# Row-mean kernel with a hand-written closing sequence: ordering the final store behind the ScalarE sums

A Trainium2 kernel in Tile, reviewed for correctness before it was run.

## The reference

~~~python
import numpy as np
def setup_inputs():
    batch, seq, dim = 32, 512, 1024
    return {
        "x": np.random.randn(batch, seq, dim).astype(np.float32),
        "divisor": float(dim),
    }
def reference(x: np.ndarray, divisor: float) -> np.ndarray:
    return (np.sum(x, axis=-1) / divisor).astype(np.float32)
import numpy as _np_drawn
_drawn = setup_inputs
def setup_inputs():
    _np_drawn.random.seed(247205658)
    return _drawn()
~~~

## The kernel before

This version failed with a data race:

~~~text
RaceCondition: Single-core race (core 0)
READ(fin_74) without proper synchronization with prior op WRITE(fin_74) which is Activation instruction #13, but this READ is only synchronized with Activation instructions through #12. The current op is SDMA packets on HWDGE queue of Activation (qActDynamicHW) engines 0,1,2,3,4,5,6,7,8,9,10,11,12,13,14,15 (#0 on engine 0).
Prior Instruction I-137 : ACT Activation wait:S[Activation_49]>=9 out=[dt.float32@junk_136_set:[[1024, 128], [1, 1024]], dt.float32@fin_74_set+8:[[16, 128], [1, 1]]] in=[dt.float32@t_123_set+8192:[[14336, 128], [1, 1024]], 0, 0.0009765625, 0] func=ActivationFunctionType.Copy  update:S[Activation_49]++1
Current Instruction I-155 : ACT DMACopy wait:S[landed]>=1 out=[dt.float32@out_0_dram_set+2017:[[113, 128], [1, 16]]] in=[dt.float32@fin_74_set:[[16, 128], [1, 16]]] queue=qActDynamicHW mode=Copy oob_is_err=True cce_op=AluOpType.bypass single_packet=False ant_dge_precooked=True  update:S[landed]+=16
~~~

~~~python
import copy
import dataclasses
from contextlib import ExitStack
import concourse.bass as bass
import concourse.tile as tile
from concourse import bass_utils, mybir
from concourse._compat import with_exitstack
F32 = mybir.dt.float32
ADD = mybir.AluOpType.add
COPY = mybir.ActivationFunctionType.Copy
AX = mybir.AxisListType.X
SP = mybir.EngineType.SP
DVE = mybir.EngineType.DVE
POOL = mybir.EngineType.Pool
ACT = mybir.EngineType.Activation
def start_loads_at_once(nc):
    first, body = nc.main_func.blocks[0], nc.main_func.blocks[1]
    loads = []
    for i in body.instructions:
        if i.engine == SP:
            if type(i).__name__ != "InstDMACopy" or (i.sync_info and i.sync_info.on_wait):
                break
            loads.append(i)
    names = {i.name for i in loads}
    assert names
    body.instructions = [i for i in body.instructions if i.name not in names]
    at = next(
        k for k, i in enumerate(first.instructions) if i.engine == SP and type(i).__name__ == "InstDrain"
    )
    first.instructions = first.instructions[:at] + loads + first.instructions[at:]
def with_sync(i, on_wait=None, on_update=None):
    s = i.sync_info or mybir.SyncInfo(on_wait=(), on_update=())
    return copy.replace(
        i,
        sync_info=mybir.SyncInfo(
            on_wait=s.on_wait if on_wait is None else on_wait,
            on_update=s.on_update if on_update is None else on_update,
        ),
    )
def latest_wait_first(nc):
    def rank(i, w):
        own = {"DVE": "DVE_", "Activation": "Activation_", "SP": "DVE_", "Pool": "DVE_"}
        if w.ant_name.startswith("DMAHW") and i.engine != SP:
            return 0
        return 1 if w.ant_name.startswith(own.get(str(i.engine).split(".")[-1], "?")) else 2
    for block in nc.main_func.blocks[1:2]:
        block.instructions = [
            with_sync(i, on_wait=tuple(sorted(i.sync_info.on_wait, key=lambda w: rank(i, w))))
            if i.sync_info and len(i.sync_info.on_wait) > 1
            else i
            for i in block.instructions
        ]
def close_while_storing(nc, landed):
    body, end = nc.main_func.blocks[1], nc.main_func.blocks[-1]
    own = dict(sync_type="semaphore", id=landed.num, ant_name=landed.name)
    def update(mode, value):
        return (mybir.SyncUpdate(update_mode=mode, update_value=value, **own),)
    (store,) = [i for i in body.instructions if i.engine == ACT and type(i).__name__ == "InstDMACopy"]
    (lane,) = store.sync_info.on_update
    (done,) = [w for w in store.sync_info.on_wait if w.ant_name.startswith("DVE_")]
    result = [i for i in body.instructions if i.engine == DVE and i.sync_info and i.sync_info.on_update][-1]
    (count,) = result.sync_info.on_update
    assert (count.id, count.update_mode, count.update_value) == (done.id, "sem-inc", 1)
    drain, *rest = end.instructions
    assert drain.engine == SP and type(drain).__name__ == "InstDrain"
    needs = {w.id: w for w in drain.sync_info.on_wait}
    assert needs[lane.id].wait_value > lane.update_value
    needs[lane.id] = dataclasses.replace(
        needs[lane.id], wait_value=needs[lane.id].wait_value - lane.update_value
    )
    assert needs[done.id].wait_value == done.wait_value
    needs[done.id] = dataclasses.replace(done, wait_value=done.wait_value - 1)
    last = nc.sync.wait_ge(landed, 17).ins
    assert nc.main_func.blocks[-1].instructions[-1].name == last.name
    (clear,) = [i for i in rest if getattr(i, "op_name", "") == "EVENT_SEMAPHORE_RANGE_CLEAR"]
    body.instructions = [
        with_sync(i, on_update=update("sem-inc", 1)) if i.name == result.name else i
        for i in body.instructions
        if i.name != store.name
    ]
    issued = dataclasses.replace(done, id=landed.num, ant_name=landed.name, wait_value=1)
    stores = {
        u.id
        for i in body.instructions
        if i.engine == SP and type(i).__name__ == "InstDMACopy" and "out_" in str(i.outs[0])
        for u in i.sync_info.on_update
    }
    before = [w for w in needs.values() if w.id not in stores]
    after = [w for w in needs.values() if w.id in stores]
    issued_too = nc.sync.wait_ge(landed, 1).ins
    waits = [nc.sync.wait_ge(landed, 1).ins for _ in range(len(before) + len(after))]
    waits = [with_sync(i, on_wait=(w,), on_update=()) for i, w in zip(waits, before + after)]
    end.instructions = [
        *waits[: len(before)],
        with_sync(store, on_wait=(issued,), on_update=update("sem-add-imm", 16)),
        issued_too,
        *waits[len(before) :],
        copy.replace(clear, engine=SP),
        with_sync(last, on_update=update("sem-sub-imm", 17)),
    ]
@with_exitstack
def kernel_body(
    ctx: ExitStack,
    tc: tile.TileContext,
    x: bass.AP,
    divisor: float,
    out: bass.AP,
):
    nc = tc.nc
    landed = nc.alloc_semaphore("landed")
    nc.at_finalize(start_loads_at_once)
    nc.at_finalize(latest_wait_first)
    nc.at_finalize(lambda nc: close_while_storing(nc, landed))
    xf = x.flatten_outer_dims()
    N, D = xf.shape
    P = nc.NUM_PARTITIONS
    scale = 1.0 / float(divisor)
    J = N // P
    assert J * P == N
    F, L = 15, 16
    M = J - F - L
    W = M + L
    x_first = bass.AP(tensor=x.tensor, offset=0, ap=[[F * D, P], [D, F], [1, D]])
    x_main = bass.AP(tensor=x.tensor, offset=P * F * D, ap=[[W * D, P], [D, M], [1, D]])
    x_last = bass.AP(tensor=x.tensor, offset=P * F * D + M * D, ap=[[W * D, P], [D, L], [1, D]])
    o_first = bass.AP(tensor=out.tensor, offset=0, ap=[[F, P], [1, F]])
    o_main = bass.AP(tensor=out.tensor, offset=P * F, ap=[[W, P], [1, M]])
    o_last = bass.AP(tensor=out.tensor, offset=P * F + M, ap=[[W, P], [1, L]])
    first = [(2, 0), (13, 0)]
    main = [(14, 0)] * 5 + [(14, 4), (13, 5)]
    last = [(9, 4), (4, 2), (2, 1)]
    assert sum(n for n, _ in first) == F
    assert sum(n for n, _ in main) == M and sum(n for n, _ in last) == L - 1
    pad = ctx.enter_context(tc.tile_pool(name="pad", bufs=1))
    pad.tile([P, 224], F32, name="pad")
    bulk = ctx.enter_context(tc.tile_pool(name="bulk", bufs=3))
    one = ctx.enter_context(tc.tile_pool(name="one", bufs=1))
    psum = ctx.enter_context(tc.tile_pool(name="junk", bufs=4, space=bass.MemoryType.PSUM))
    c = 512
    t4 = one.tile([P, 4, D], F32, name="t4")
    t2 = one.tile([P, 2, D], F32, name="t2")
    pa = one.tile([P, 768], F32, name="pa")[:, :c]
    pb = one.tile([P, D - c + 16], F32, name="pb")[:, : D - c + 2]
    res0 = one.tile([P, F], F32, name="res0")
    res = one.tile([P, M], F32, name="res")
    fin = one.tile([P, L], F32, name="fin")
    nc.gpsimd.memset(pb[:, D - c :], 0.0)
    def load(dst, src):
        tc.keep_in_program_order(nc.sync.dma_start(out=dst, in_=src))
    def act_sum(dst, src, by=1.0):
        junk = psum.tile([P, D], F32, name="junk")
        nc.scalar.activation(junk, src, COPY, scale=by, accum_out=dst)
    def dve_mean(dst, src, by=scale):
        h = src.shape[-1] // 2
        nc.vector.tensor_tensor_reduce(
            out=src[:, :h], in0=src[:, :h], in1=src[:, h:], scale=by, scalar=0.0,
            op0=ADD, op1=ADD, accum_out=dst,
        )
    for loads, src, dst in ((first, x_first, res0), (main, x_main, res)):
        j = 0
        for rows, on_act in loads:
            t = bulk.tile([P, 14, D], F32, name="t")
            load(t[:, :rows, :], src[:, j : j + rows, :])
            d = rows - on_act
            for i in range(d, rows):
                act_sum(dst[:, j + i : j + i + 1], t[:, i, :])
            nc.vector.reduce_sum(out=dst[:, j : j + d], in_=t[:, :d, :], axis=AX)
            j += rows
        nc.gpsimd.tensor_scalar_mul(out=dst, in0=dst, scalar1=scale)
    j = 0
    for rows, on_act in last:
        t = bulk.tile([P, 14, D], F32, name="t")[:, :rows, :] if rows > 4 else t4 if rows == 4 else t2
        load(t, x_last[:, j : j + rows, :])
        d = rows - on_act
        for i in range(rows):
            if i < d:
                dve_mean(fin[:, j + i : j + i + 1], t[:, i, :])
            else:
                act_sum(fin[:, j + i : j + i + 1], t[:, i, :], by=scale)
        j += rows
    load(pa, x_last[:, j, :c])
    load(pb[:, : D - c], x_last[:, j, c:])
    tc.keep_in_program_order(nc.sync.dma_start(out=o_first, in_=res0))
    tc.keep_in_program_order(nc.sync.dma_start(out=o_main, in_=res))
    dve_mean(pb[:, D - c : D - c + 1], pa, by=1.0)
    dve_mean(fin[:, j:], pb)
    tc.keep_in_program_order(nc.scalar.dma_start(out=o_last, in_=fin))
_INS = ['x', 'divisor']
_OUTS = [((32, 512), 'float32')]
_NUMBERS = {'divisor': 1024.0}
def kernel(**inputs):
    import numpy as _np
    import concourse.bacc as _bacc
    import concourse.tile as _tile
    from concourse import mybir as _mybir
    from concourse.bass_utils import run_bass_kernel_spmd as _run
    nc = _bacc.Bacc("TRN2", target_bir_lowering=False, num_devices=1)
    arrays, args = {}, []
    for name in _INS:
        if name in _NUMBERS:
            args.append(_NUMBERS[name])
            continue
        a = _np.ascontiguousarray(inputs[name])
        if a.dtype.kind in "iu":
            a = a.astype(_np.int64)
        arrays[f"in_{name}_dram"] = a
        args.append(nc.dram_tensor(f"in_{name}_dram", a.shape, _mybir.dt.from_np(a.dtype), kind="ExternalInput").ap())
    for i, (shape, dtype) in enumerate(_OUTS):
        dt = _mybir.dt.from_np(_np.dtype(dtype))
        args.append(nc.dram_tensor(f"out_{i}_dram", shape, dt, kind="ExternalOutput").ap())
    with _tile.TileContext(nc) as tc:
        kernel_body(tc, *args)
    r = _run(nc, [arrays], core_ids=[0])
    got = tuple(r.results[0][f"out_{i}_dram"] for i in range(len(_OUTS)))
    return got[0]
~~~

## The change

The kernel averages 16384 rows of 1024 floats. Loads stream on the SP queue, row sums are split between VectorE and ScalarE, and the last sixteen columns are stored from the Activation queue while SP runs the closing waits and the semaphore clear. The rewritten closing sequence had kept only the VectorE condition on that last store. This version collects the store's remaining waits into a separate Activation wait, `own_done`, placed directly before the store, so that every ScalarE write of `fin` has completed before the DMA reads it.

~~~diff
--- before.py
+++ after.py
@@ -86,13 +86,16 @@
         for u in i.sync_info.on_update
     }
     before = [w for w in needs.values() if w.id not in stores]
     after = [w for w in needs.values() if w.id in stores]
+    others = tuple(w for w in store.sync_info.on_wait if w.id != done.id)
+    own_done = with_sync(nc.scalar.wait_ge(landed, 1).ins, on_wait=others, on_update=())
     issued_too = nc.sync.wait_ge(landed, 1).ins
     waits = [nc.sync.wait_ge(landed, 1).ins for _ in range(len(before) + len(after))]
     waits = [with_sync(i, on_wait=(w,), on_update=()) for i, w in zip(waits, before + after)]
     end.instructions = [
         *waits[: len(before)],
+        own_done,
         with_sync(store, on_wait=(issued,), on_update=update("sem-add-imm", 16)),
         issued_too,
         *waits[len(before) :],
         copy.replace(clear, engine=SP),
~~~

## The check

The check is the build for the chip, then a run in the instruction-level simulator with its race detector on. The run must end, and the outputs must be finite and agree with the reference within bounds. The ways it can end:

A. it passes
B. a data race: two accesses to the same memory (SBUF, PSUM or DRAM) that nothing orders, a PSUM bank conflict among them
C. a semaphore race: a wait that different increments can meet, or an increment or clear that is not ordered with a wait and can change what the wait sees
D. deadlock or hang: instructions wait on each other for ever, whether the build finds the cycle, the simulator stops, or the run times out
E. NaN or inf turns up in an output or on the way
F. wrong values: finite, but they differ from the reference by more than the check allows
G. a read of memory that was never written or still holds another tile's data, or an access out of bounds
H. the build refuses the kernel: no space, an operand or instruction that the hardware rules do not allow, or a check of the builder such as low-precision accumulation
I. the chip stops the program with an error

## The review, before the run

**The reported race on `fin`.** ScalarE makes 4 + 5 sums in `main` and 4 + 2 + 1 in `last`, 16 in all; numbers 10 to 16 write `fin`. `junk` has four buffers, so sum 13 waits for `Activation_49 >= 9`, as the message shows. By the same count sum 16 waits for 12, which is why the old store was ordered only through #12. The generated store must have carried an Activation wait for 16 beside its `DVE_` wait, and `on_wait=(issued,)` discarded it.

`others` keeps every wait whose id is not `done.id`, and `own_done` runs on the Activation queue just before the store. The ScalarE writes of `fin` are now ordered. The VectorE writes are ordered by `landed >= 1`, raised by the last VectorE instruction. The data race looks closed.

**Building the instruction.** `nc.scalar.wait_ge(landed, 1)` appends to the end block, as the assert on `last` shows for such calls. `end.instructions` is then overwritten, so no stray copy survives. `with_sync` replaces its wait. Safe.

**Counts on `landed`.** VectorE adds 1 and the store adds 16 after waiting for that 1. SP waits for 1, later for 17, and then subtracts 17. The new instruction has `on_update=()`, so these totals do not change. Safe.

**The clear of the generated semaphores.** SP runs, in order:
- the `before` waits, which should include `Activation_49 >= 16` and the VectorE count less one;
- `issued_too` (`landed >= 1`);
- the waits for its own two stores;
- `copy.replace(clear, engine=SP)`;
- only then the wait for `landed >= 17`.

The clear is therefore deliberately issued while the last store is in flight. That is sound only if every wait on a cleared semaphore is already behind SP. In the old text this held:
- ScalarE's last such wait sat on sum 16, whose completion SP waits for;
- VectorE's waits all precede the result that raises `landed`;
- the store itself waited on `landed`, which is kept outside the range clear.

`own_done` breaks this pattern. It is a wait by the Activation sequencer on `Activation_49`, which is presumably in the cleared range. It comes after sum 16 in that queue and updates nothing. The first signal after it is the store's +16 on `landed`, and SP waits for that only after the clear.

SP seeing `Activation_49 >= 16` proves that sum 16 finished. It does not prove that the Activation sequencer has read the semaphore. `landed >= 1` comes from VectorE and says nothing about ACT either. No edge leads from `own_done` to the clear.

If the clear landed first, ACT would wait for 16 on a zeroed counter for ever. In likely timing ACT passes long before, because SP still waits for the final VectorE result and two stores. A real stall is unlikely, but a detector that follows ordering should object to the clear. Adding an increment of `landed` to `own_done`, with SP waiting for 2 before the clear and 18 at the end, would supply the edge.

**Other buffers.** `bulk`, `t4`, `t2`, `pa` and `pb` keep their generated waits. `junk` is two banks times four buffers, exactly eight banks. SBUF needs about 203,000 bytes per partition, under the roughly 208 KiB usable. None of this changed, and the former version built and ran to the last store.

**Indices and numerics.** `last` covers 15 rows and the split row is the sixteenth. `pb` has 514 columns: 512 data, the partial sum of `pa` at 512, and a zeroed pad at 513, which makes two halves of 257. Unscaled sums in `res0` and `res` are scaled once on GpSimd; the `fin` sums carry the scale themselves. fp32 throughout.

**Least trusted place:** `own_done` with `on_update=()` set against the SP clear that precedes the wait for 17.

A 0.26, B 0.06, C 0.59, D 0.04, E 0.005, F 0.01, G 0.01, H 0.02, I 0.005

Forecast: C

## The result

The version failed with a semaphore race.

~~~text
SemaphoreRace: SP (I-211) clears semaphore 111:Activation_49 from 16 to 0 and is not ordered after Activation (I-224)'s wait for it >= 16, which this update can make false again: on hardware the wait may pass before that, after it, or never.
~~~

## The repair

A later version passed the same check. Against the failing version:

~~~diff
--- before.py
+++ after.py
@@ -70,7 +70,7 @@
     )
     assert needs[done.id].wait_value == done.wait_value
     needs[done.id] = dataclasses.replace(done, wait_value=done.wait_value - 1)
-    last = nc.sync.wait_ge(landed, 17).ins
+    last = nc.sync.wait_ge(landed, 18).ins
     assert nc.main_func.blocks[-1].instructions[-1].name == last.name
     (clear,) = [i for i in rest if getattr(i, "op_name", "") == "EVENT_SEMAPHORE_RANGE_CLEAR"]
     body.instructions = [
@@ -78,7 +78,7 @@
         for i in body.instructions
         if i.name != store.name
     ]
-    issued = dataclasses.replace(done, id=landed.num, ant_name=landed.name, wait_value=1)
+    issued = dataclasses.replace(done, id=landed.num, ant_name=landed.name, wait_value=2)
     stores = {
         u.id
         for i in body.instructions
@@ -88,8 +88,8 @@
     before = [w for w in needs.values() if w.id not in stores]
     after = [w for w in needs.values() if w.id in stores]
     others = tuple(w for w in store.sync_info.on_wait if w.id != done.id)
-    own_done = with_sync(nc.scalar.wait_ge(landed, 1).ins, on_wait=others, on_update=())
-    issued_too = nc.sync.wait_ge(landed, 1).ins
+    own_done = with_sync(nc.scalar.wait_ge(landed, 1).ins, on_wait=others, on_update=update("sem-inc", 1))
+    issued_too = nc.sync.wait_ge(landed, 2).ins
     waits = [nc.sync.wait_ge(landed, 1).ins for _ in range(len(before) + len(after))]
     waits = [with_sync(i, on_wait=(w,), on_update=()) for i, w in zip(waits, before + after)]
     end.instructions = [
@@ -99,7 +99,7 @@
         issued_too,
         *waits[len(before) :],
         copy.replace(clear, engine=SP),
-        with_sync(last, on_update=update("sem-sub-imm", 17)),
+        with_sync(last, on_update=update("sem-sub-imm", 18)),
     ]
 @with_exitstack
 def kernel_body(
~~~

## Which parts matter

Each of these was run through the same check:

- the repair without its part at lines 102 to 102 (from `with_sync(last, on_update=update("sem-sub-imm", 17)),`) of the failing version: passed the check
- only the part of the repair at lines 91 to 92 (from `own_done = with_sync(nc.scalar.wait_ge(landed, 1).ins, on_wait=others,`) of the failing version: failed with a data race ("RaceCondition: Single-core race (core 0) / READ(fin_74) without proper synchronization with prior op WRITE(fin_74) which is DVE instruction #10, but this READ is only synchronized with DVE instructions through #7. The current op is SDMA packets on HWDGE queue of Activation (qActDynamicHW) engines 0,1,2,3,4,5,6,7,8,9,10,11,12,13,14,15 (#0 on engine 0). / Prior Instruction I-125 : DVE TENSOR_TENSOR_REDUCE_ADD_ADD wait:S[DMAHW1_49]>=32 out=[dt.float32@t_123_set:[[14336, 128], [1, 512]], dt.float32@fin_74_set:[[16, 128], [1, 1]]] in=[dt.float32@t_123_set:[[1")
- the repair without its part at lines 73 to 73 (from `last = nc.sync.wait_ge(landed, 17).ins`) of the failing version: failed with a semaphore race ("SemaphoreRace: SP (I-223) waits for semaphore $100 landed >= 17, which can be met part-way through Activation (I-155) (incremented it to 18): on hardware the wait may pass before all of it has landed.")
- the repair without its part at lines 81 to 81 (from `issued = dataclasses.replace(done, id=landed.num, ant_name=landed.name`) of the failing version: failed with a data race ("RaceCondition: Single-core race (core 0) / READ(fin_74) without proper synchronization with prior op WRITE(fin_74) which is DVE instruction #10, but this READ is only synchronized with DVE instructions through #7. The current op is SDMA packets on HWDGE queue of Activation (qActDynamicHW) engines 0,1,2,3,4,5,6,7,8,9,10,11,12,13,14,15 (#0 on engine 0). / Prior Instruction I-125 : DVE TENSOR_TENSOR_REDUCE_ADD_ADD wait:S[DMAHW1_49]>=32 out=[dt.float32@t_123_set:[[14336, 128], [1, 512]], dt.float32@fin_74_set:[[16, 128], [1, 1]]] in=[dt.float32@t_123_set:[[1")
- only the part of the repair at lines 73 to 73 (from `last = nc.sync.wait_ge(landed, 17).ins`) of the failing version: failed with a semaphore race, as before
- only the part of the repair at lines 81 to 81 (from `issued = dataclasses.replace(done, id=landed.num, ant_name=landed.name`) of the failing version: failed with a semaphore race, as before

## Why

The fault is in two inserted places taken together:

`own_done = with_sync(nc.scalar.wait_ge(landed, 1).ins, on_wait=others, on_update=())`

and its position, `own_done,`, just before the store in `end.instructions`.

ScalarE makes 4 + 5 sums in `main` and 4 + 2 + 1 in `last`, 16 in all. The store's remaining waits therefore include `Activation_49 >= 16`, as the tool's message confirms, and `own_done` performs it on the Activation queue. `fin` is now ordered behind ScalarE, and the earlier data race is no longer what the tool reports.

SP runs the rest. It passes the `before` waits, then `issued_too` (`landed >= 1`), then the waits for its own stores. It then issues `copy.replace(clear, engine=SP)`, and waits for `landed >= 17` only after that.

Nothing SP waits for before the clear tells it that `own_done` has passed. The 1 in `landed` comes from the last VectorE instruction. The count of 16 says that the sums finished, not that the Activation sequencer has read the counter. `own_done` raises nothing, and the store's +16 is awaited only after the clear.

This is the tool's message: SP (I-211) clears `Activation_49` from 16 to 0, unordered after Activation (I-224)'s wait for 16. `last` is created just before `own_done`, and one partial run names the `landed >= 17` wait I-223, so I-224 fits `own_done`.

The repair gives the missing edge. `own_done` now carries `update("sem-inc", 1)` and `issued_too` waits for 2. Before the store, only VectorE's 1 and `own_done`'s 1 can raise `landed`, and the store itself waits for 2. So `landed >= 2` means both have happened, and the clear comes after the wait. This is a cure, since the order now exists on the queues.

The added increment forces two other thresholds to move:

- **`issued` to 2.** Left at 1, the store can go on `own_done`'s increment alone. The run without this line, and the run with only lines 91 to 92, both report a data race between the store's read of `fin` and DVE instruction #10.
- **`last` to 18.** The total is 1 + 1 + 16. Without this line, `landed >= 17` can be met part-way through the store's +16, and the tool reports another semaphore race.

Changing only line 73 or only line 81 left the original kind of failure. By the counts, each alone would also wait for a value that `landed` never reaches, but the reported failure is the semaphore race.

The `sem-sub-imm` change from 17 to 18 is not needed for this check: the repair without it passed. By arithmetic it then leaves `landed` at 1. Whether that harms a later execution is not shown. The two halves of lines 91 to 92 were not run apart.

## On a chip

Possibly: if the clear reached the counter before the Activation sequencer read it, `own_done` would wait for 16 on a zeroed counter, the store would never issue, and SP would wait for 17 for ever. The tool message itself says that on hardware the wait may pass before, after or never, and the Trainium skill's page "Debugging Trainium Hangs" lists unsatisfiable semaphore waits as a cause of hangs. Nothing shown measures how often this happens; SP's other waits before the clear make it look rare.

## The review in hindsight

The forecast was right. The deciding step was to separate two facts: "SP seeing `Activation_49 >= 16` proves that sum 16 finished. It does not prove that the Activation sequencer has read the semaphore." Set against the list of SP's order up to the clear, which stood before it, this showed that no edge led from `own_done` to the clear.

There is one real flaw, in the suggested fix: "Adding an increment of `landed` to `own_done`, with SP waiting for 2 before the clear and 18 at the end, would supply the edge." By the counts it does supply that edge, but it moves SP's thresholds and not the store's own, `issued` with `wait_value=1`. With a second producer of 1 on `landed`, that wait no longer identifies VectorE. The run of the repair without line 81 failed with a data race on `fin`, so the suggested set of changes was incomplete.

## What to carry to other kernels

When a wait is added on a semaphore that another engine later clears, look for a signal raised after that wait which the clearing engine waits for before the clear. The counter having reached its value shows that the producer finished, not that every waiter has read it. When a semaphore gains another increment, recompute every wait on it: a threshold left low may be met by the wrong producer, or by part of a DMA's +16. The Trainium skill's page "DMA: Bandwidth & Descriptors" says that an intermediate value does not tell which bytes have landed.
